# A change to a kernel

A Trainium2 kernel in raw Bass. Each change is traced through the code before it is run; then its result is given, and at the end why.

## The inputs

From the reference program:

~~~python
D_MODEL = 1024
BATCH = 1
SEQ = 512
DEPTH = 2
N_MIXERS = 2
PLE_DIM = 256
ATT_HEADS = 16
ATT_HEAD_DIM = 64
ATT_WIDTH = ATT_HEADS * ATT_HEAD_DIM
QUERY_BLOCK = 128
REC_HEADS = 8
REC_KEY_DIM = 128
REC_VAL_DIM = 128
REC_WIDTH = REC_HEADS * REC_KEY_DIM
REC_VWIDTH = REC_HEADS * REC_VAL_DIM
CHUNK = 64
N_ATT_LAYERS = (DEPTH + 1) // 2
N_REC_LAYERS = DEPTH // 2
EPS = 1e-6
DEPTH_2 = 1
HEAD_DIM = 64
N_HEADS_A = 8
N_HEADS_B = 8
WIDTH_A = N_HEADS_A * HEAD_DIM
WIDTH_B = N_HEADS_B * HEAD_DIM
ROPE_DIM = HEAD_DIM // 4
ROPE_THETA = 500000.0
IDX_HEADS = 8
IDX_DIM = 64
TOPK_MAX = 256
BLOCK_Q = 128
D_FF = 4 * D_MODEL
IN_SPLITS = (WIDTH_A, WIDTH_A, WIDTH_A,
             WIDTH_B, WIDTH_B, WIDTH_B,
             IDX_HEADS * IDX_DIM, IDX_DIM,
             IDX_HEADS,
             D_MODEL, D_MODEL)
IN_COLS = sum(IN_SPLITS)
_drawn_inputs = setup_inputs
def setup_inputs(seed=0):
    out = dict(first_inputs(seed))
    for name, value in second_inputs(seed + 1).items():
        if name != "x":
            out[name + "_2"] = value
    return out
def setup_inputs(seed=0):
    import zlib
    import numpy as np
    out = dict(_drawn_inputs(seed))
    spreads = {}
    factors = {'b_ada_2': 4.807, 'g_post_mix_2': 3.677, 'g_pre_ffn_2': 3.712, 'g_post_ffn_2': 3.82}
    for name, (base, spread) in spreads.items():
        noise = np.random.default_rng([zlib.crc32(name.encode()), seed]).standard_normal(out[name].shape)
        drawn = base * np.exp(spread * noise) if base else spread * noise
        out[name] = __import__('jax').numpy.asarray(drawn.astype(out[name].dtype))
    for name, factor in factors.items():
        out[name] = (out[name] * factor).astype(out[name].dtype)
    return out
~~~

## The kernel

This version passes the check below. Parts that the changes do not touch are left out, as marked.

~~~python
from contextlib import ExitStack
import numpy as np
import concourse.bass as bass
from concourse import mybir
P = 128
T = 512
TT = T // P
D = 1024
KT = D // P
G = 512
HD = 64
NEG = -3.0e38
# ... lines 13 to 15 left out
STK_STEPS = 12
# ... lines 17 to 37 left out
TV = "DDDDAADDADDAA"
# ... lines 39 to 44 left out
STAGES = [
    ("tv0", "AAAA", 2, 0, 0), ("v0", "AAAA", 2, 0, 0), ("fl0", "A", 0, 0, 0), ("q0", "A" * 8, 4, 0, 0), ("ka0", "AAAA", 2, 0, 0),
    ("kb0", "AAAAA", 2, 0, 0), ("ada_c", "A", 0, 0, 0), ("g0", "", 4, 0, 0),
# ... lines 48 to 54 stand in the diff
]
OUT2 = (0, 1, 2, 5)
BASE, WHO, _at = {}, "", [0, 0, 0, 0]
for _name, _who, *_use in STAGES:
    BASE[_name] = tuple(_at)
# ... lines 60 to 68 left out
PRODUCTS = [("B11", "A11", 1), ("T1", "S1", 5), ("B22", "S4", 3), ("T3", "S3", 7), ("B21", "A12", 2), ("T2", "S2", 6), ("T4", "A22", 4)]
LAST_OF_K0, LAST_OF_K1 = 2 * 3 + 1, 2 * 4 + 1
def tiles_done(step):
# ... lines 72 to 77 stand in the diff
    return sum(dense[:t + 2]) // KT
class Chain:
    def __init__(self, eng, sem):
        self.eng, self.sem, self.n = eng, sem, 0
    def mark(self, ins):
        self.n += 1
        ins.then_inc(self.sem, 1)
    def wait(self):
        self.eng.wait_ge(self.sem, self.n)
    def after(self, ins):
        self.mark(ins)
        self.wait()
def build(nc, a):
    ctx = ExitStack()
    with ctx:
# ... lines 93 to 100 left out
        slot = {x: slots[:, 4096 * j:4096 * j + 4096] for j, x in enumerate("ABCD")}
        feat = {x: slot[x][:, :].rearrange("p (k t) -> p k t", k=KT) for x in "ABCD"}
        tok = {x: slot[x][:, :].rearrange("p (t d) -> p t d", t=TT) for x in "ABCD"}
        xh, xl = sb("xh", [P, KT, T], F32R), sb("xl", [P, KT, T], F32R)
        y_at = nc.sbuf_base
        yh = sb("yh", [P, KT, T], F32R)
        yl_at = nc.sbuf_base
        yl = sb("yl", [P, KT, T], F32R)
# ... lines 109 to 121 left out
        ev = sb("ev", [P, 4, T])
        grow_at = nc.sbuf_base
        grow = sb("gain_row", [P, D])
        mask_at = nc.sbuf_base
        mask = sb("causal_mask", [P, T])
        ident = sb("ident", [P, P])
        small = sb("small_columns", [P, P + KT])
        gain0 = small[:, P:P + KT]
        modc, c_col = small[:, 0:48], small[:, 48:56]
        g_mix, g_post_mix, g_ffn, g_post_ffn = (small[:, 56 + 8 * j:64 + 8 * j] for j in range(4))
# ... lines 132 to 138 stand in the diff
        stat = sb("stat", [P, 64])
        stat2 = sb("stat2", [P, 32])
        sel_neg = sb("head_select_neg", [P, 16], F32R)
        m8 = sb("max8", [P, 8])
# ... lines 143 to 149 stand in the diff
        wki_l = nc.alloc_sbuf_tensor_at("w_ki_lo", [P, KT, P], F32R, offset=at["B"] + 8192)
        ki_raw = feat["A"][:, 7, :]
        idx_r = [feat["B"][:, j, :] for j in range(4)]
        x_cols = feat["D"]
        ada_w = [wk[:, 0:4, :], wk[:, 4:8, :], wl[:, 0:4, :]]
        ada_acc = [wl[:, j, :] for j in range(4, 8)] + [ev[:, j, :] for j in range(4)] + [wl[:, j, :] for j in range(4, 8)]
        ada_rows = ada_acc[0]
        msum = stat2[:, 0:32]
        p_cols = slot["C"][:, 0:1024].rearrange("p (k t) -> p k t", k=2)
        junk = [slot["C"][:, 2048 + D * j:3072 + D * j] for j in range(2)]
        mod_rows = slot["C"][0:48, 1024:1152]
        p_h = nc.alloc_sbuf_tensor_at("p_hi", [P, 2, T], F32R, offset=at["D"])
        p_l = nc.alloc_sbuf_tensor_at("p_lo", [P, 2, T], F32R, offset=at["D"] + 4096)
        g_row, s_row = slot["B"][:, 0:D], slot["B"][:, D:2 * D]
        g_row3, s_row3 = slot["A"][:, 0:D], slot["A"][:, D:2 * D]
        wfl = slot["B"][:, 3 * D:4 * D].rearrange("p (k n) -> p k n", k=KT)
# ... lines 166 to 199 left out
            return wk[:, 6 + tile, :] if tile < 2 else feat["A"][:, tile - 2, :]
# ... lines 201 to 212 left out
        ps = ctx.enter_context(nc.psum_tensor("banks", [P, 8, 512], F32))
        w_landed = [sem(f"w_landed{s}") for s in range(SLOTS)]
        w_split, w_ready, w_free = sem("w_split"), sem("w_ready"), sem("w_free")
        bank_full, free = sem("bank_full"), {"A": sem("free_act"), "D": sem("free_dve")}
        ev_free, hi_done = sem("ev_free"), sem("hi_done")
# ... lines 218 to 221 left out
        def sg(name):
            if name not in S:
                S[name] = sem(name)
            return S[name]
        def emptied(n):
            return free[WHO[n]], WHO[:n + 1].count(WHO[n])
        def cols(w, c0, n=G, k0=0, kn=4):
# ... lines 229 to 240 left out
        def by_bank(c, n):
            released[c] = (bank_full, n + 1)
# ... lines 243 to 251 left out
        def by_out_and_ple(l):
# ... lines 253 to 258 left out
            by_bank(BASE[f"pg{l}"][1] + 3, gate_bank(l, 7))
        def by_values(name):
            by_count(BASE[name][1])
            by_bank(BASE[name][1] + 1, BASE[name][0] + TV_V[3])
# ... lines 263 to 266 left out
        by_bank(BASE["kb0"][1] + 1, BASE["kb0"][0] + 4)
# ... lines 268 to 271 left out
        by_groups("fq1", 4)
        by_tiles("g1")
        by_out_and_ple(1)
# ... lines 275 to 281 stand in the diff
        by_tiles("gb2")
        for g in range(4):
            by_bank(BASE["merge2"][1] + g, BASE["merge2"][0] + 4 * g + 3)
        by_groups("outa2", 1)
        by_count(BASE["outb2"][1])
        by_bank(BASE["outb2"][1] + 1, out_bank(2, 3))
        by_count(BASE["norm3"][1])
        by_bank(BASE["norm3"][1] + 1, BASE["norm3"][0] + 9)
        n, c = BASE["ffn"][0], BASE["ffn"][1]
        for i in range(1, 9):
            if i < 8:
                by_group(c, n)
                by_bank(c + 2, n + 4 + LAST_OF_K0)
                by_bank(c + 3, n + 4 + LAST_OF_K1)
                n, c = n + 18, c + 4
            else:
                for g in range(2):
                    by_bank(c + g, n + 4 * g + 3)
# ... lines 300 to 303 left out
        def _(sp):
# ... lines 305 to 318 left out
            def load_beside(w, c0):
                for t in range(4):
                    s = slot_of()
                    sp.dma_start(beside_r[s], cols(w, c0 + t * 256, 256, kn=KT)).then_inc(w_landed[s], 16)
# ... lines 323 to 354 left out
            sp.wait_ge(bank_full, BASE["outb0"][0] + 4)
# ... lines 356 to 397 left out
        def _(pool):
            for c in range(BASE["ffn"][1]):
# ... lines 400 to 405 left out
                if c == BASE["norm3"][1] + 1:
                    for k in range(4):
                        pool.wait_ge(sg("n3_hi"), k + 1)
                        ins = pool.tensor_tensor(wlo[s][:, k, :], raw[s][:, k, :], wh[s][:, k, :].bitcast(F32), ALU.subtract)
# ... lines 410 to 414 left out
                for k in range(kn):
                    ins = pool.tensor_tensor(wlo[s][:, k, :], raw[s][:, k, :], wh[s][:, k, :].bitcast(F32), ALU.subtract)
                ins.then_inc(w_ready, 1)
            rounded, c = [BASE["ffn"][1] - 2], BASE["ffn"][1]
            def whole_chunk(c):
# ... lines 420 to 422 left out
                for k in range(4):
                    ins = pool.tensor_tensor(wlo[s][:, k, :], raw[s][:, k, :], wh[s][:, k, :].bitcast(F32), ALU.subtract)
                ins.then_inc(w_ready, 1)
            def low_of_b(s, n, rounds, made):
                pool.wait_ge(w_split, rounded[0] + rounds)
                pool.wait_ge(sg("t_made"), made)
                for k in range(2):
                    ins = pool.tensor_tensor(by_k_l[s][:, k, n, :], by_k_r[s][:, k, n, :], by_k_h[s][:, k, n, :].bitcast(F32), ALU.subtract)
                ins.then_inc(w_ready, 1)
            def low_of_t(j, rounds, dst, made):
                pool.wait_ge(w_split, rounded[0] + rounds)
                pool.wait_ge(sg("t_made"), made)
                for k in range(2):
                    ins = pool.tensor_tensor(dst[:, k, :], t_raw[j][:, k, :], t_high[j][:, k, :].bitcast(F32), ALU.subtract)
# ... lines 437 to 454 left out
        def _(pe):
            def wait_bank(n):
                if n >= 8:
                    pe.wait_ge(*emptied(n - 8))
            def bank(n):
                return ps[:, n % 8, :]
# ... lines 461 to 471 left out
            def group(n, c, feature_major, act_h=xh, act_l=xl, a0=0, chunks=2, kn=4, ready=None, tile_ready=None, between=None, lows_done=None, skipped=0, gap=0):
                for ch in range(chunks):
                    pe.wait_ge(w_ready, (c - 2 if lows_done is None else lows_done) + ch + 1)
                    for m in range(4):
                        at_bank = n + m + (gap if m else 0)
                        if ch == 0:
                            wait_bank(at_bank)
                            if tile_ready:
                                pe.wait_ge(*tile_ready(m))
                        for k in range(kn):
                            if ready and m == 0:
                                pe.wait_ge(ready[0], ready[1] + 4 * ch + k + 1)
                            mm = three(bank(at_bank), (c + ch) % SLOTS, k, act_h, act_l, a0 + 4 * ch + k, m,
                                       feature_major, ch == 0 and k == 0, ch == chunks - 1 and k == kn - 1)
                        if ch == chunks - 1:
                            mm.then_inc(bank_full, 1 if m else 1 + skipped)
                        elif m == 3:
                            mm.then_inc(w_free, 1)
                        if between:
                            between(ch, m)
# ... lines 492 to 511 left out
            def groups(name, count, kinds, skip=0, **kw):
                n0, c0 = BASE[name][0] + 4 * skip, BASE[name][1] + 2 * skip
# ... lines 514 to 526 left out
            def norm_and_values(name, ready):
                n0, c, _, _ = BASE[name]
# ... lines 529 to 572 left out
            def attention(x, pairs, bias, side, dense, probs, turned, q_of, k_of, v_of, ahead=None):
# ... lines 574 to 576 left out
                def scores(t):
# ... lines 578 to 580 left out
                    for q, c in ATT_ROWS[r]:
                        kw = (q + 1) * P
                        for e, out in enumerate(score_banks(t, c, kw)):
                            hs = slice(HD * e, HD * e + HD)
# ... lines 585 to 589 left out
                def biases(t, q, c):
                    i, r = divmod(t, 3)
                    kw = (q + 1) * P
                    for e, out in enumerate(score_banks(t, c, kw)):
                        hs = slice(HD * e, HD * e + HD)
# ... lines 595 to 674 left out
            def modulation_rows(ch, m):
                n = BASE["ada_r"][0]
                if ch == 1 and m == 0:
# ... lines 678 to 683 left out
                    mm.then_inc(bank_full, 1)
            groups("kb0", 1, True, between=modulation_rows, gap=1)
            n = BASE["ada_c"][0]
            pe.wait_ge(*emptied(BASE["ada_r"][0]))
# ... lines 688 to 691 left out
            mm.then_inc(bank_full, 1)
# ... lines 693 to 696 left out
            def out_and_ple(l):
                groups(f"outa{l}", 1, False, act_h=yh, act_l=yl, ready=(sg("rec_split" if l else "fox_split"), 0),
                       tile_ready=None if l else lambda m: (sg("fox_out"), 8 if m == 3 else 7),
# ... lines 700 to 702 left out
                if l == 1:
# ... lines 704 to 706 left out
                    pe.transpose(bank(n)[:, 0:P], small[:, 0:P], ident[:, :]).then_inc(bank_full, 3)
                groups(f"outb{l}", 1, False, act_h=yh, act_l=yl, skipped=0 if l else 2)
                n0, c0, _, _ = BASE[f"mid{l}"]
                pe.wait_ge(*emptied(BASE[f"pt{l}"][0] + 1))
# ... lines 711 to 744 left out
            pe.drain().then_inc(bank_full, 1)
            n = BASE["outa1"][0]
            pe.wait_ge(*emptied(n - 5))
            pe.sem_inc(sg("rec_full"), 2)
            for i in range(4):
# ... lines 750 to 752 left out
                for s in range(8):
                    if (i, s) == (0, 1):
                        pe.wait_ge(*emptied(n - 2))
                        pe.wait_ge(*emptied(n - 1))
# ... lines 757 to 806 left out
            norm_and_values("tv2", sg("tv2_xn"))
            def permuted(n, m, matrix, src):
                pe.wait_ge(*emptied(m))
                wait_bank(n)
                pe.matmul(bank(n), matrix, src, start=True, stop=True).then_inc(bank_full, 1)
            n, c, _, _ = BASE["qi2"]
            group(n, c, True)
            wait_bank(n + 4)
            pe.wait_ge(sg("ki_split"), 1)
            for k in range(KT):
                pe.matmul(bank(n + 4), wki_h[:, k, :], xh[:, k, :], start=k == 0, stop=False)
# ... lines 818 to 836 stand in the diff
                        pe.wait_ge(w_ready, c + (ch - 1))
                    for k in range(4):
                        mm = three(bank(n), (c + ch) % SLOTS, k, xh, xl, 4 * ch + k, m, False, ch == 0 and k == 0, ch == 1 and k == 3)
# ... lines 840 to 860 stand in the diff
                    pe.wait_ge(sg("stk_sigmoids"), 2 * (t - 1))
                for q, c in STK_ROWS[r]:
                    for e in range(2):
                        hs = slice(HD * e, HD * e + HD)
                        mm = pe.matmul(ps[:, 2 * (t % 2) + e, c:c + (q + 1) * P], feat["D"][hs, i, q * P:q * P + P],
                                       feat["D"][hs, 4 + i, 0:(q + 1) * P], start=True, stop=True)
                        if (q, c) == STK_ROWS[r][-1]:
                            mm.then_inc(sg("stk_z"), 1)
            def stick_turns(t):
                pe.wait_ge(sg("stk_att"), t + 1)
                for e in range(2):
                    for c in range(0, STK_COLS[t % 3], P):
                        tr = pe.transpose(ps[:, 4 + e, c:c + P], stk_att[t % 3][:, e, c:c + P], ident[:, :])
                tr.then_inc(sg("stk_turned"), 1)
            def stick_output(t):
                i, r = divmod(t, 3)
                if r == 0:
                    pe.wait_ge(*((sg("top_out"), 4) if i == 0 else (sg("stk_out"), i)))
                pe.wait_ge(sg("stk_moved"), t + 1)
# ... lines 880 to 888 left out
            def stick_beside(units):
                for _ in range(units):
# ... lines 891 to 895 left out
            attention("top", 4, False, "ga2", TOP_DENSE, top_s, top_p, lambda i: feat["B"][:, i, :], lambda i: feat["B"][:, 4 + i, :],
                      lambda j, hd: tok["C"][:, j, HD * hd:HD * hd + HD], ahead=first_scores)
            stick_beside(STK_AHEAD)
            for t in range(STK_STEPS):
                if t > 0:
                    stick_output(t - 1)
                if t + 2 < STK_STEPS:
                    stick_scores(t + 2)
                stick_beside(STK_DENSE[t][0])
                stick_turns(t)
# ... lines 906 to 916 stand in the diff
            group_by_halves(BASE["outb2"][0], BASE["outb2"][1], xh, xl, last=out_bank(2, 3), ahead_of_last=lambda: turn_rows(0))
            n0, c, _, _ = BASE["norm3"]
            turn_rows(1)
            def half_of(half, m, ch):
                cut, s, w = slice(2 * half * P, 2 * half * P + 2 * P), (c + ch) % SLOTS, slice(m * P, m * P + P)
                out = bank(n0 + 6 + m)[:, cut]
# ... lines 923 to 927 left out
            pe.wait_ge(*emptied(turned_rows(1) + 1))
# ... lines 929 to 934 left out
            pe.wait_ge(*emptied(turned_rows(3) + 1))
            for ch in range(2):
                for m in range(4):
                    mm = half_of(1, m, ch)
                    if ch == 1:
                        mm.then_inc(bank_full, 1)
                    elif m == 3:
                        mm.then_inc(w_free, 1)
            n, c, _, _ = BASE["ffn"]
# ... lines 944 to 951 left out
            for i in range(1, 9):
                if i < 8:
                    group(n, c, True, lows_done=ready)
                    n, c, ready = n + 4, c + 2, ready + 2
                    pe.wait_ge(ev_free, u0 + 4 * i + 4)
                    for j, (w_name, y_name, _) in enumerate(PRODUCTS):
# ... lines 958 to 962 left out
                        for m in range(2):
# ... lines 964 to 969 left out
                            mm.then_inc(bank_full, 1)
                    n, c, ready = n + 14, c + 2, ready + 6
                else:
                    pe.wait_ge(ev_free, u0 + 4 * i + 4)
# ... lines 974 to 976 left out
        def _(act):
            A = Chain(act, act_self)
# ... lines 979 to 986 left out
            def high_after(name, d=0):
                high(BASE[name][1] + d + 2)
            def empty(n, dst, func=ACT.Copy, **kw):
                act.wait_ge(bank_full, n + 1)
                act.activation(dst, ps[:, n % 8, :], func, **kw).then_inc(free["A"], 1)
            def empty_to_ev(n, u, func=ACT.Copy, **kw):
                act.wait_ge(ev_free, u + 1)
                empty(n, ev[:, u % 4, :], func, **kw)
            squares = []
            def square(name, src, total, to=None):
# ... lines 997 to 1000 left out
                act.activation(to, src, ACT.Square, scale=1.0 / 32.0, accum_out=total).then_inc(sg(name + "_squared"), 1)
# ... lines 1002 to 1005 left out
            def root(name, dst, x, bias):
                act.wait_ge(*squares[-1])
                act.activation(dst, x, ACT.Sqrt, bias=bias).then_inc(sg(name + "_root"), 1)
            def square_of_bank(name, n, total):
                act.wait_ge(bank_full, n + 1)
                square(name, ps[:, n % 8, :], total)
            def turned(name, n, t):
                for b in range(2):
                    act.wait_ge(bank_full, n + b + 1)
# ... lines 1015 to 1037 left out
            def out_and_ple(l):
# ... lines 1039 to 1041 left out
                if l == 1:
                    act.wait_ge(sg("post0"), TT)
                    act.dma_start(grow[:, :], a["norm_post"][1].partition_broadcast(P)).then_inc(sg("gain_row_in"), 16)
# ... lines 1045 to 1080 left out
                n0, _, u0, _ = BASE[f"pg{l}"]
# ... lines 1082 to 1113 left out
            def attention(x, pairs, side, dense, probs, turned, emptied, first_tile_early=False, ahead_of_last=None):
# ... lines 1115 to 1134 left out
                for t in range(steps):
# ... lines 1136 to 1139 left out
                    act.activation(turned[:, :, 0:w], ps[:, 4:6, 0:w], ACT.Copy).then_inc(sg(x + "_evac"), 1)
# ... lines 1141 to 1146 left out
            def gate_of_fox(tile):
                g, th = feat["A"][:, tile, :], feat["B"][:, tile, :]
                act.wait_ge(sg("g0_full"), tile + 1)
                act.activation(g, ps[:, 7, :], ACT.Copy, scale=0.5).then_inc(sg("g0_free"), 1)
# ... lines 1151 to 1155 left out
            for k in range(KT):
                act.wait_ge(sg(f"first_in{k if k < 2 else k // 2 + 1}"), 32 if k % 4 < 2 else 16)
                act.activation(xh[:, k, :], x_cols[:, k, :], ACT.Copy, scale=gain0[:, k:k + 1]).then_inc(sg("first_hi"), 1)
# ... lines 1159 to 1162 left out
            act.dma_start(ident[:, :], a["c_ident"]).then_inc(const_in, 16)
            A.after(act.activation(stat[:, 40:48], c_col, ACT.Silu))
            act.sem_inc(sg("c_silu"), 1)
            act.dma_start(wfl, a["c_w_fl"].rearrange("p (k n) -> p k n", k=KT)).then_inc(sg("fl_in"), 16)
            act.dma_start(mask[:, :], a["c_mask"]).then_inc(late_in, 16)
            act.dma_start(grow[:, :], a["norm_post"][0].partition_broadcast(P)).then_inc(sg("gain_row_in"), 16)
# ... lines 1169 to 1185 left out
            act.wait_ge(*emptied(n))
# ... lines 1187 to 1200 left out
            act.wait_ge(bank_full, n + 1)
            act.activation(msum.rearrange("p (i c) -> p c i", c=4), ps[:, n % 8, 0:32].rearrange("p (c i) -> p c i", c=4), ACT.Copy)\
               .then_inc(free["A"], 1)
            high_after("kb0", 1)
            act.sem_inc(sg("g0_free"), 1)
# ... lines 1206 to 1210 left out
            n0, _, u0, _ = BASE["fq1"]
# ... lines 1212 to 1219 left out
            act.dma_start(ev[:, 0, 0:192], a["c_levels"]).then_inc(const_in, 16)
# ... lines 1221 to 1223 left out
            act.sem_inc(sg("g1_free"), 1)
# ... lines 1225 to 1233 left out
            for i in range(4):
# ... lines 1235 to 1256 left out
                act.activation(r, r, ACT.Sqrt, bias=eps, scale=1.0 / P).then_inc(sg("o_root"), 1)
# ... lines 1258 to 1261 left out
                for e in range(2):
                    for j in range(TT):
                        ins = act.activation(tok["D"][:, j, (2 * i + e) * P:(2 * i + e + 1) * P], ps[:, 3 + e, j * P:j * P + P],
                                             ACT.Copy, scale=stat2[:, i * 8 + 4 * e + j:i * 8 + 4 * e + j + 1])
                    ins.then_inc(sg("rec_out"), 1)
            out_and_ple(1)
# ... lines 1268 to 1343 stand in the diff
            act.preload_act_table_set("natural_log_exp_and_others")
            def stick_sigmoid(t, of_z):
                w = STK_COLS[t % 3]
                dst = stk_att[t % 3] if of_z else stk_rest(t)
                act.wait_ge(sg("stk_masked"), t + 1)
                act.activation(dst[:, :, 0:w], ps[:, 2 * (t % 2):2 * (t % 2) + 2, 0:w], ACT.Sigmoid, scale=1.0 if of_z else -1.0)\
                   .then_inc(sg("stk_sigmoids"), 1)
# ... lines 1351 to 1357 left out
            act.sem_inc(sg("gb2_free"), 1)
# ... lines 1359 to 1367 left out
            for t in range(STK_STEPS):
# ... lines 1369 to 1376 left out
                act.activation(stk_turned[:, :, 0:w], ps[:, 4:6, 0:w], ACT.Copy).then_inc(sg("stk_moved"), 1)
# ... lines 1378 to 1387 left out
            n0, _, u0, _ = BASE["merge2"]
            for g in range(4):
                if g == 1:
                    act.wait_ge(sg("gb2_free"), 9)
# ... lines 1392 to 1399 left out
            act.wait_ge(sg("stk_out"), 4)
            act.dma_start(grow[:, :], mods.ap()[2].partition_broadcast(P)).then_inc(sg("gain_row_in"), 16)
# ... lines 1402 to 1435 left out
            act.sem_inc(w_split, 1)
# ... lines 1437 to 1441 left out
            act.dma_start(grow[:, :], mods.ap()[5].partition_broadcast(P)).then_inc(sg("gain_row_in"), 16)
            n, c, u, _ = BASE["norm3"]
# ... lines 1444 to 1447 left out
            n, c, u, _ = BASE["ffn"]
# ... lines 1449 to 1457 left out
            def high_of_y(i):
# ... lines 1459 to 1461 left out
                act.activation(right, ev[:, 2:4, :], ACT.Copy).then_inc(sg("y_hi"), 1)
                act.activation(left, ev[:, 0:2, 0:2 * P], ACT.Copy).then_inc(sg("y_hi"), 1)
# ... lines 1464 to 1493 left out
        def _(dve):
# ... lines 1495 to 1524 left out
                V.mark(dve.tensor_tensor(tok["D"][:, t, cut], h[:, t, cut], g[:, cut], ALU.mult))
# ... lines 1526 to 1538 left out
                    dve.tensor_tensor(tok["B"][:, m, 0:G], ps[:, (n + m) % 8, :], grow[:, 0:G], ALU.mult).then_inc(free["D"], 1)
# ... lines 1540 to 1542 left out
                V.mark(dve.tensor_tensor(tok["B"][:, m, G:D], ps[:, n % 8, :], grow[:, G:D], ALU.mult))
# ... lines 1544 to 1548 left out
                dve.scalar_tensor_tensor(out=h[:, m, :], in0=tok["B"][:, m, :], scalar=stat[:, 12 + m:13 + m], in1=h[:, m, :],
                                         op0=ALU.mult, op1=ALU.add).then_inc(sg(f"post{l}"), 1)
# ... lines 1551 to 1553 left out
            def out_and_ple(l):
                first_half(l)
                dve.wait_ge(sg("p_hi"), l + 1)
                dve.tensor_tensor(p_l[:, :, :], p_cols, p_h[:, :, :].bitcast(F32), ALU.subtract).then_inc(free["D"], 2)
# ... lines 1558 to 1561 left out
                n0, _, u0, _ = BASE[f"pg{l}"]
                name = f"tv{l + 1}"
                g, s_ = g_row, s_row if l else None
                def add_gated(m):
# ... lines 1566 to 1568 left out
                    hh = h[:, t, half * G:half * G + G]
                    V.after(dve.tensor_tensor(e, e, tok["A"][:, t, half * G:half * G + G], ALU.mult))
# ... lines 1571 to 1612 left out
            def attention(x, pairs, strip, probs, output, ahead, gate=None, split=None):
                steps = 3 * pairs
                def maxima(t):
                    for e in range(2):
                        dve.wait_ge(sg(x + "_scores"), 2 * t + (e + 1))
                        for q, c in ATT_ROWS[t % 3]:
                            kw, k = (q + 1) * P, 2 * q + e
# ... lines 1620 to 1722 left out
            dve.sem_inc(sg("fl_split"), 1)
# ... lines 1724 to 1728 left out
            V.wait()
# ... lines 1730 to 1733 left out
            for m in range(TT):
                x, x_h, x_l = (y[:, 4:8, m * P:m * P + P] for y in (x_cols, xh, xl))
                dve.wait_ge(bank_full, BASE["v0"][0] + m + 1)
# ... lines 1737 to 1758 left out
            dve.wait_ge(*emptied(BASE["ada_c"][0]))
            modulation_columns(0, 32, msum)
            n0, _, u0, _ = BASE["fq1"]
            for m in range(8):
                dve.wait_ge(*emptied(n0 + m))
                e = ev[:, (u0 + m) % 4, :]
                V.mark(dve.tensor_scalar(feat["B"][:, m, :], e, lbc[:, 0, m:m + 1], lbc[:, 1, m:m + 1], ALU.mult, ALU.add))
                V.after(dve.tensor_scalar(feat["C"][:, m, :], e, lbc[:, 5, m:m + 1], lbc[:, 0, m:m + 1], ALU.mult, ALU.add))
                dve.sem_inc(ev_free, 1)
# ... lines 1768 to 1773 left out
                dve.sem_inc(sg("f_ready"), 1)
# ... lines 1775 to 1780 left out
            dve.sem_inc(free["D"], 1)
            dve.sem_inc(sg("r_cleared"), 1)
# ... lines 1783 to 1791 left out
                dve.scalar_tensor_tensor(out=feat["B"][:, k, :], in0=ps[:, b, :], scalar=ocol[:, 0:1], in1=gate1(k),
                                         op0=ALU.mult, op1=ALU.mult).then_inc(sg("o_gated"), 1)
            def split_output(k):
                dve.wait_ge(sg("o_gated"), k + 1)
                V.after(dve.tensor_copy(yh[:, k, :], feat["B"][:, k, :]))
                dve.tensor_tensor(yl[:, k, :], feat["B"][:, k, :], yh[:, k, :].bitcast(F32), ALU.subtract).then_inc(sg("rec_split"), 1)
            for i in range(4):
# ... lines 1799 to 1802 left out
                        dve.tensor_tensor(q_[e], q_[e], feat["B"][:, 2 * i + e, :], ALU.mult).then_inc(sg("lev_qk"), 1)
# ... lines 1804 to 1829 left out
                for e in range(2):
                    dve.wait_ge(sg("state_add"), 2 * i + (e + 1))
                    for j in range(TT - 1):
# ... lines 1833 to 1839 left out
                        dve.sem_inc(sg("state"), 1)
# ... lines 1841 to 1845 left out
            for k in range(4, 6):
                split_output(k)
            for e in range(2):
# ... lines 1849 to 1888 stand in the diff
                strip, w = isc[:, KOFF[q]:KOFF[q] + kw], tw[:, 0:kw]
                for r in range(first, last):
                    V.after(dve.max(m8[:, :], w if r else strip))
# ... lines 1892 to 1895 left out
                e = eq[:, 0:kw]
# ... lines 1897 to 1901 left out
                V.after(dve.scalar_tensor_tensor(out=e, in0=strip, scalar=stat[:, 25:26], in1=e, op0=ALU.is_le, op1=ALU.mult))
                V.after(dve.tensor_tensor(w, w, e, ALU.add))
# ... lines 1904 to 1923 stand in the diff
                    stick_mask(0)
                    stick_mask(1)
# ... lines 1926 to 1932 left out
            def stick_products(t):
                w, rest = STK_COLS[t % 3], stk_rest(t)
                dve.wait_ge(sg("stk_sigmoids"), 2 * t + 2)
                for e in range(2):
                    for q, c in STK_ROWS[t % 3]:
# ... lines 1938 to 1940 left out
                        V.mark(dve.tensor_tensor_scan(x, x, x, 1.0, ALU.mult, ALU.bypass))
                V.wait()
# ... lines 1943 to 1945 left out
            def stick_split(i):
                dve.wait_ge(sg("stk_o"), i + 1)
                V.after(dve.tensor_copy(yh[:, i + 4, :], ps[:, 6, :]))
                dve.tensor_tensor(yl[:, i + 4, :], ps[:, 6, :], yh[:, i + 4, :].bitcast(F32), ALU.subtract)\
                   .then_inc(sg("stk_out"), 1)
            for t in range(STK_STEPS):
# ... lines 1952 to 1957 left out
                if t == STK_STEPS - 2:
                    dve.wait_ge(sg("gb2_free"), 3)
                    for j in range(2):
                        dve.tensor_copy(feat["D"][:, 3 + 4 * j, :], ev[:, j, :]).then_inc(sg("gb2_moved"), 1)
            stick_split(3)
            n0, _, u0, s0 = BASE["merge2"]
            for g in range(4):
                for m in range(4):
                    k = 4 * (g // 2) + m
                    dve.wait_ge(*emptied(n0 + 4 * g + m))
# ... lines 1968 to 1972 left out
                        V.after(dve.tensor_tensor(e, e, feat["D"][:, GATE_B[k], :], ALU.mult))
# ... lines 1974 to 1976 left out
                    dve.sem_inc(ev_free, 1)
# ... lines 1978 to 1993 left out
            def squared_relu(n, u):
                for m in range(4):
                    dve.wait_ge(*emptied(n + m))
                    e = ev[:, (u + m) % 4, :]
                    V.mark(dve.tensor_tensor(e, e, e, ALU.mult))
                V.wait()
            def sums_of_y():
# ... lines 2001 to 2004 left out
                V.wait()
                V.after(dve.tensor_tensor(s2, s1, left[:, :, 0:2 * P], ALU.subtract))
                V.after(dve.tensor_tensor(s4, right[:, :, 0:2 * P], s2, ALU.subtract))
                dve.sem_inc(sg("sums_made"), 1)
            def lows_of_y(i):
# ... lines 2010 to 2012 left out
                V.wait()
                dve.sem_inc(ev_free, 4)
            def landed(c):
                dve.wait_ge(w_landed[c % SLOTS], 16 * (c // SLOTS + 1))
            def t_made(ins):
                V.after(ins)
                dve.sem_inc(sg("t_made"), 1)
            squared_relu(n + 6, BASE["norm3"][2])
            n, c, u, s = BASE["ffn"]
            for i in range(1, 8):
# ... lines 2023 to 2034 left out
                if i == 7:
                    dve.sem_inc(sg("sums_made"), 1)
# ... lines 2037 to 2039 left out
                for j, (_, _, p) in enumerate(PRODUCTS):
                    for m in range(2):
                        b, x = n + 2 * j + m, product_sum(p, m)
                        dve.wait_ge(bank_full, b + 1)
                        if i == 1:
                            ins = dve.tensor_copy(x, ps[:, b % 8, :])
                        else:
                            ins = dve.tensor_tensor(x, x, ps[:, b % 8, :], ALU.add)
                        V.mark(ins)
                        dve.wait_ge(dve_self, V.n)
                        dve.sem_inc(free["D"], 1)
                    if i == 7 and 1 <= j < 5:
                        dve.wait_ge(sg("y_hi"), 3 * 7 + j)
                        dve.tensor_tensor(xl[:, j - 1, :], ev[:, j - 1, :], xh[:, j - 1, :].bitcast(F32), ALU.subtract).then_inc(ev_free, 1)
# ... lines 2054 to 2069 left out
                dve.tensor_tensor(y, y, ps[:, (n + m) % 8, :], ALU.add).then_inc(free["D"], 1)
# ... lines 2071 to 2073 left out
                V.after(dve.tensor_tensor(tok["D"][:, t, 0:G], tok["B"][:, t, 0:G], grow[:, 0:G], ALU.mult))
# ... lines 2075 to 2078 left out
                dve.tensor_tensor(y, y, ps[:, (n + m) % 8, :], ALU.add).then_inc(free["D"], 1)
                dve.wait_ge(*emptied(n + m))
                V.mark(dve.tensor_tensor(tok["D"][:, t, G:D], y, grow[:, G:D], ALU.mult))
                dve.wait_ge(sg("post3_root"), t + 1)
                V.after(dve.reciprocal(stat[:, 12 + t:13 + t], stat[:, 12 + t:13 + t]))
                dve.scalar_tensor_tensor(out=h[:, t, :], in0=tok["D"][:, t, :], scalar=stat[:, 12 + t:13 + t], in1=h[:, t, :],
                                         op0=ALU.mult, op1=ALU.add).then_inc(sg("final"), 1)
def constants():
# ... lines 2087 to 2101 left out
    fcos, fsin, perm = np.ones((P, T), np.float32), np.zeros((P, T), np.float32), np.zeros((P, 3, P), np.float32)
# ... lines 2103 to 2146 left out
~~~

## The check

Each version is built for the chip and then run in the instruction-level simulator with its race detector on. The run must end, and the outputs must be finite and agree with the reference within bounds. A version can fail by a data race, a semaphore race, a deadlock, NaN or inf, wrong values, a read of memory that it has not written, or a refusal by the build. The simulator fills memory that was never written with NaN and refuses most reads of bytes that still belong to an earlier tile.

## Change 1, to the kernel above

~~~diff
--- before.py
+++ after.py
@@ -48,7 +48,7 @@
     *out_stages(0, []),
     ("tv1", TV, 2, 0, 0), ("v1", "AAAA", 2, 0, 0), ("fq1", "A" * 16, 8, 8, 0), ("ada_l", "D", 0, 0, 0), ("g1", "", 4, 0, 0),
     *out_stages(1, [("modt", "A", 0, 0, 0)]),
-    ("tv2", TV, 2, 0, 0), ("qi2", "AAAAAAADDDAA", 2, 4, 0), ("vb2", "AAAAAAA" * 4, 2, 0, 0), ("qka2", "A" * 8, 4, 0, 0),
+    ("tv2", TV, 2, 0, 0), ("qi2", "AAAAADDD", 2, 0, 0), ("vb2", "AAAAAAA" * 4, 2, 0, 0), ("qka2", "A" * 8, 4, 0, 0),
     ("b2", "A" * 8, 4, 0, 0), ("ga2", "", 4, 0, 0), ("gb2", "", 4, 0, 0), ("merge2", "A" * 16, 4, 16, 8),
     ("outa2", "DDDD", 2, 0, 0), ("outb2", "DDDDDD", 2, 0, 0), ("norm3", "DDDDDDAAAA", 2, 4, 0),
     ("ffn", ("AAAA" + "D" * 14) * 7 + "D" * 8, 30, 28, 0),
@@ -72,6 +72,10 @@
     return (STK_AHEAD + sum(a + b for a, b in STK_DENSE[:step + 1])) // KT
 def gate_bank(l, m):
     return BASE[f"tv{l + 1}"][0] + TV_G if m == 7 else BASE[f"pg{l}"][0] + m
+def values_bank(m):
+    return BASE["vb2"][0] + (0, 1, 8, 15)[m]
+def index_bank(m, j):
+    return BASE["vb2"][0] + (2, 9, 16, 22)[m] + j
 def rows_of_steps(t):
     return 8 * (t // 3) + ATT_COUNT[t % 3]
 def tiles_behind(dense, t):
@@ -132,7 +136,7 @@
         lb_in = small[:, 88:104].rearrange("p (l k) -> p l k", l=2)
         ocol, bfc, sel, eps = small[:, 104:105], small[:, 105:106], small[:, 106:122], small[:, 122:123]
         mods = nc.dram_tensor("mod_rows", (6, D), F32)
-        straight, swapped, turned_by_rope = (nc.dram_tensor(x, (2, P, T), F32) for x in ("rope_straight", "rope_swapped", "rope_turned"))
+        straight, swapped, turned_by_rope = (nc.dram_tensor(x, (3, P, T), F32) for x in ("rope_straight", "rope_swapped", "rope_turned"))
         def rows_of_heads(x, g, hh, f, n):
             return x.ap()[g].rearrange("(m e f) t -> e f m t", e=2, f=16)[hh, f:f + n]
         lbc = sb("lb_cols", [P, 6, KT])
@@ -143,7 +147,7 @@
         one_in_32 = sb("one_in_32", [P, 34])
         perm = slot["D"][:, 3072:3200]
         rope = [slot["D"][:, 2048:2560], slot["D"][:, 2560:3072]]
-        rope_rows = [slot["D"][:, 3584:4096], slot["A"][:, 0:T]]
+        rope_rows = [slot["D"][:, 3584:4096], grow[:, 512:1024]]
         dup, perm_dup = slot["D"][:, 3200:3328], slot["D"][:, 3328:3456]
         wki = slot["B"][:, 2 * D:3 * D].rearrange("p (k n) -> p k n", k=KT)
         wki_h = nc.alloc_sbuf_tensor_at("w_ki_hi", [P, KT, P], F32R, offset=at["B"] + 12288)
@@ -275,7 +279,7 @@
         by_values("tv2")
         by_groups("qi2", 1)
         by_count(BASE["vb2"][1])
-        by_bank(BASE["vb2"][1] + 1, BASE["vb2"][0] + 21)
+        by_bank(BASE["vb2"][1] + 1, values_bank(3))
         by_groups("qka2", 2)
         by_groups("b2", 2)
         by_tiles("ga2")
@@ -818,19 +822,16 @@
                 pe.matmul(bank(n + 4), wki_h[:, k, :], xl[:, k, :], start=False, stop=False)
                 mm = pe.matmul(bank(n + 4), wki_l[:, k, :], xh[:, k, :], start=False, stop=k == KT - 1)
             mm.then_inc(bank_full, 1)
-            pe.wait_ge(sg("rope_in"), 48)
-            permuted(n + 5, n, perm, ev[:, 0, :])
-            permuted(n + 6, n + 1, perm, ev[:, 1, :])
-            permuted(n + 7, n + 4, dup, ki_raw)
-            permuted(n + 8, n + 4, perm_dup, ki_raw)
-            wait_bank(n + 9)
+            pe.wait_ge(sg("rope_in"), 80)
+            permuted(n + 5, n + 4, dup, ki_raw)
+            permuted(n + 6, n + 4, perm_dup, ki_raw)
+            wait_bank(n + 7)
             for t in range(TT):
-                mm = pe.transpose(bank(n + 9)[:, t * P:t * P + P], ki_raw[:, t * P:t * P + P], ident[:, :])
+                mm = pe.transpose(bank(n + 7)[:, t * P:t * P + P], ki_raw[:, t * P:t * P + P], ident[:, :])
             mm.then_inc(bank_full, 1)
-            permuted(n + 10, n + 2, perm, ev[:, 2, :])
-            permuted(n + 11, n + 3, perm, ev[:, 3, :])
-            n, c, _, _ = BASE["vb2"]
-            for m in range(TT):
+            c = BASE["vb2"][1]
+            def values(m):
+                n = values_bank(m)
                 wait_bank(n)
                 for ch in range(2):
                     if m == 0:
@@ -840,21 +841,29 @@
                     if ch == 0 and m == TT - 1:
                         mm.then_inc(w_free, 1)
                 mm.then_inc(bank_full, 1)
-                pe.wait_ge(sg("roped"), 1)
-                pe.wait_ge(ev_free, BASE["qi2"][2] + 5 + m)
+            def index_scores(m):
                 for q in range(1, TT):
                     kw = (q + 1) * P
                     for e in range(2):
-                        wait_bank(n + 2 * q + e - 1)
+                        wait_bank(index_bank(m, 2 * q - 2 + e))
                     for e in range(2):
                         hs = slice(HD * e, HD * e + HD)
-                        pe.matmul(bank(n + 2 * q + e - 1)[:, 0:kw], feat["A"][hs, m, q * P:q * P + P], ki_raw[hs, 0:kw],
+                        pe.matmul(bank(index_bank(m, 2 * q - 2 + e))[:, 0:kw], feat["A"][hs, m, q * P:q * P + P], ki_raw[hs, 0:kw],
                                   start=True, stop=True).then_inc(bank_full, 1)
-                n += 7
+            values(0)
+            values(1)
+            pe.wait_ge(sg("roped"), 1)
+            pe.wait_ge(sg("rope_back"), 32)
+            index_scores(0)
+            values(2)
+            index_scores(1)
+            values(3)
+            index_scores(2)
+            index_scores(3)
             groups("qka2", 2, True)
             groups("b2", 2, True)
             all_banks_free("merge2")
-            pe.wait_ge(sg("rope_back"), 64)
+            pe.wait_ge(sg("rope_back"), 96)
             def stick_scores(t):
                 i, r = divmod(t, 3)
                 if t >= 2:
@@ -906,11 +915,12 @@
                 stick_beside(STK_DENSE[t][1])
             stick_output(STK_STEPS - 1)
             n0, c0, _, _ = BASE["merge2"]
-            def banks_of_stick(m):
-                return {5: (sg("stk_moved"), STK_STEPS), 6: (sg("stk_out"), 4), 7: (sg("gb2_free"), 9),
-                        0: (sg("stk_sigmoids"), 2 * STK_STEPS)}[(n0 + m) % 8]
+            def banks_of_stick(n):
+                b = n % 8
+                return (sg("stk_sigmoids"), 2 * STK_STEPS) if b < 4 else {4: (sg("stk_moved"), STK_STEPS), 5: (sg("stk_out"), 4),
+                                                                        6: (sg("stk_out"), 4), 7: (sg("gb2_free"), 9)}[b]
             for g in range(4):
-                group(n0 + 4 * g, c0 + g, True, act_h=yh, act_l=yl, a0=4 * (g % 2), chunks=1, tile_ready=banks_of_stick if g == 0 else None)
+                group(n0 + 4 * g, c0 + g, True, act_h=yh, act_l=yl, a0=4 * (g % 2), chunks=1, tile_ready=(lambda m: banks_of_stick(n0 + 4 * g + m)) if g < 2 else None)
             groups("outa2", 1, False, ready=(sg("merged"), 0))
             def turn_rows(t):
                 turn(turned_rows(t), t, tok["D"], (sg("norm3_xn"), t + 1))
@@ -1268,76 +1278,89 @@
             act.dma_start(rope[0], a["c_cos"]).then_inc(sg("rope_in"), 16)
             act.dma_start(rope[1], a["c_sin"]).then_inc(sg("rope_in"), 16)
             act.dma_start(slot["D"][:, 3072:3456], a["c_perm"]).then_inc(sg("rope_in"), 16)
+            act.dma_start(rope_rows[0], a["c_cos_rows"]).then_inc(sg("rope_in"), 16)
+            act.dma_start(rope_rows[1], a["c_sin_rows"]).then_inc(sg("rope_in"), 16)
+            def rope_tiles(g):
+                return feat["A"][:, 0:4, :] if g == 0 else feat["B"][:, 4 * g - 4:4 * g, :]
             def rope_out(g):
                 for hh in range(2):
-                    act.dma_start(rows_of_heads(straight, g, hh, 0, 16), feat["B"][HD * hh:HD * hh + 16, 4 * g:4 * g + 4, :])\
+                    act.dma_start(rows_of_heads(straight, g, hh, 0, 16), rope_tiles(g)[HD * hh:HD * hh + 16])\
                        .then_inc(sg("rope_out"), 16)
                     for f in (0, 8):
-                        act.dma_start(rows_of_heads(swapped, g, hh, f, 8), feat["B"][HD * hh + 8 - f:HD * hh + 16 - f, 4 * g:4 * g + 4, :])\
+                        act.dma_start(rows_of_heads(swapped, g, hh, f, 8), rope_tiles(g)[HD * hh + 8 - f:HD * hh + 16 - f])\
                            .then_inc(sg("rope_out"), 16)
             def rope_rows_back(g):
                 act.wait_ge(sg("rope_out"), 96 * (g + 1))
                 for j, x in enumerate((straight, swapped)):
-                    act.dma_start(ev[:, 2 * g + j, :], x.ap()[g]).then_inc(sg("rope_rows"), 16)
+                    act.dma_start(ev[:, 2 * (g % 2) + j, :], x.ap()[g]).then_inc(sg("rope_rows"), 16)
             def roped_out(g):
                 act.wait_ge(sg("roped"), g + 2)
-                act.dma_start(turned_by_rope.ap()[g], ev[:, 2 * g, :]).then_inc(sg("roped_out"), 16)
+                act.dma_start(turned_by_rope.ap()[g], ev[:, 2 * (g % 2), :]).then_inc(sg("roped_out"), 16)
             def roped_back(g):
                 act.wait_ge(sg("roped_out"), 16 * (g + 1))
                 for hh in range(2):
-                    act.dma_start(feat["B"][HD * hh:HD * hh + 16, 4 * g:4 * g + 4, :], rows_of_heads(turned_by_rope, g, hh, 0, 16))\
+                    act.dma_start(rope_tiles(g)[HD * hh:HD * hh + 16], rows_of_heads(turned_by_rope, g, hh, 0, 16))\
                        .then_inc(sg("rope_back"), 16)
             def rope_group(g, scale, between):
-                n = BASE["qka2"][0] + 4 * g
-                high_after("qka2", 2 * g)
+                n = BASE["qka2"][0] + 4 * g - 4
+                high_after("qka2", 2 * g - 2)
                 for m in range(4):
-                    empty(n + m, feat["B"][:, 4 * g + m, :], scale=scale)
+                    empty(n + m, feat["B"][:, 4 * g - 4 + m, :], scale=scale)
                     if m == 0:
                         between()
-                high_after("qka2", 2 * g + 1)
+                high_after("qka2", 2 * g - 1)
                 act.wait_ge(*emptied(n + 3))
                 rope_out(g)
-            n, _, u, _ = BASE["qi2"]
+            n = BASE["qi2"][0]
             high_after("qi2", 0)
             for m in range(4):
-                empty_to_ev(n + m, u + m)
+                empty(n + m, feat["A"][:, m, :])
+            act.wait_ge(*emptied(n + 3))
+            act.wait_ge(ev_free, BASE["qka2"][2] + 4)
+            rope_out(0)
             empty(n + 4, ki_raw)
+            rope_rows_back(0)
             high_after("qi2", 1)
-            for m, b in enumerate((5, 6, 10, 11)):
-                empty(n + b, feat["A"][:, m, :])
-            n = BASE["vb2"][0]
-            for m in range(TT):
-                empty(n + 7 * m, tok["C"][:, m, G:D])
-                if m == 1:
-                    high_after("vb2", 0)
+            roped_out(0)
+            roped_back(0)
+            def relu_scores(m):
                 for j in range(6):
                     b = 6 * m + j
                     if b >= 4:
                         act.wait_ge(sg("idx_acc"), b - 3)
-                    act.wait_ge(bank_full, n + 7 * m + j + 2)
+                    i = index_bank(m, j)
+                    act.wait_ge(bank_full, i + 1)
                     kw = (j // 2 + 2) * P
-                    act.activation(idx_r[b % 4][:, 0:kw], ps[:, (n + 7 * m + j + 1) % 8, 0:kw], ACT.Relu).then_inc(free["A"], 1)
+                    act.activation(idx_r[b % 4][:, 0:kw], ps[:, i % 8, 0:kw], ACT.Relu).then_inc(free["A"], 1)
+            def values_out(m):
+                empty(values_bank(m), tok["C"][:, m, G:D])
+            values_out(0)
+            values_out(1)
+            high_after("vb2", 0)
+            relu_scores(0)
+            values_out(2)
+            relu_scores(1)
+            values_out(3)
+            relu_scores(2)
+            relu_scores(3)
             high_after("vb2", 1)
             act.wait_ge(sg("idx_acc"), 24)
-            act.dma_start(rope_rows[0], a["c_cos_rows"]).then_inc(sg("rope_in"), 16)
-            act.dma_start(rope_rows[1], a["c_sin_rows"]).then_inc(sg("rope_in"), 16)
-            act.wait_ge(ev_free, BASE["qka2"][2] + 4)
-            rope_group(0, HD ** -0.5, lambda: None)
-            rope_group(1, 1.0, lambda: rope_rows_back(0))
-            roped_out(0)
+            rope_group(1, HD ** -0.5, lambda: None)
+            rope_group(2, 1.0, lambda: rope_rows_back(1))
+            roped_out(1)
             high_after("b2", 0)
             for m in range(4):
                 empty(BASE["b2"][0] + m, feat["D"][:, m, :], scale=HD ** -0.5)
                 if m == 0:
-                    roped_back(0)
-                    rope_rows_back(1)
+                    roped_back(1)
+                    rope_rows_back(2)
             high_after("b2", 1)
-            roped_out(1)
+            roped_out(2)
             high_after("b2", 2)
             for m in range(4):
                 empty(BASE["b2"][0] + 4 + m, feat["D"][:, 4 + m, :])
                 if m == 0:
-                    roped_back(1)
+                    roped_back(2)
             high_after("b2", 3)
             act.dma_start(strict_neg, a["c_strict"]).then_inc(const_in, 16)
             act.sem_inc(sg("ga2_free"), 1)
@@ -1849,40 +1872,36 @@
                 gate_output(3, e, (2, 5)[e])
                 split_output(6 + e)
             out_and_ple(1)
-            dve.wait_ge(sg("rope_in"), 48)
-            def rope_tile(n, u, dst):
-                dve.wait_ge(*emptied(n))
-                e = ev[:, u % 4, :]
-                V.mark(dve.tensor_tensor(dst, dst, rope[1], ALU.mult))
-                V.mark(dve.tensor_tensor(e, e, rope[0], ALU.mult))
-                V.wait()
-                V.after(dve.tensor_tensor(dst, dst, e, ALU.add))
-                dve.sem_inc(ev_free, 1)
-            n, _, u, _ = BASE["qi2"]
-            ki_sin, turned = feat["A"][:, 4, :], ps[:, (n + 9) % 8, :].rearrange("p (t c) -> p t c", t=TT)
-            dve.wait_ge(bank_full, n + 10)
-            V.mark(dve.tensor_tensor(ki_raw, ps[:, (n + 7) % 8, :], rope[0], ALU.mult))
-            V.mark(dve.tensor_tensor(ki_sin, ps[:, (n + 8) % 8, :], rope[1], ALU.mult))
+            dve.wait_ge(sg("rope_in"), 80)
+            n = BASE["qi2"][0]
+            ki_sin, turned = feat["A"][:, 4, :], ps[:, (n + 7) % 8, :].rearrange("p (t c) -> p t c", t=TT)
+            def rope_of_group(g):
+                r, w = ev[:, 2 * (g % 2), :], ev[:, 2 * (g % 2) + 1, :]
+                dve.wait_ge(sg("rope_rows"), 32 * (g + 1))
+                V.mark(dve.tensor_tensor(r, r, rope_rows[0], ALU.mult))
+                V.after(dve.tensor_tensor(w, w, rope_rows[1], ALU.mult))
+                dve.tensor_tensor(r, r, w, ALU.add).then_inc(sg("roped"), 1)
+            dve.wait_ge(bank_full, n + 8)
+            V.mark(dve.tensor_tensor(ki_raw, ps[:, (n + 5) % 8, :], rope[0], ALU.mult))
+            V.mark(dve.tensor_tensor(ki_sin, ps[:, (n + 6) % 8, :], rope[1], ALU.mult))
             V.after(dve.tensor_scalar(stat2[:, 0:32].rearrange("p (t h) -> p t h", t=TT), turned[:, :, 64:72], ISCALE, None, ALU.mult))
             dve.sem_inc(free["D"], 3)
             V.after(dve.tensor_tensor(ki_raw, ki_raw, ki_sin, ALU.add))
             dve.sem_inc(sg("roped"), 1)
+            rope_of_group(0)
             def index_sums(m):
                 for j in range(6):
                     b, q, hh = 6 * m + j, j // 2 + 1, 2 * m + j % 2
                     kw = (q + 1) * P
                     strip = isc[:, KOFF[q]:KOFF[q] + kw]
-                    dve.wait_ge(*emptied(BASE["vb2"][0] + 7 * m + j + 1))
+                    dve.wait_ge(*emptied(index_bank(m, j)))
                     V.after(dve.scalar_tensor_tensor(out=strip, in0=idx_r[b % 4][:, 0:kw],
                                                      scalar=stat2[:, 8 * q + hh:8 * q + hh + 1],
                                                      in1=mask[:, 384 - q * P:512] if hh == 0 else strip,
                                                      op0=ALU.mult, op1=ALU.add))
                     dve.sem_inc(sg("idx_acc"), 1)
-            for m, b in enumerate((5, 6, 10, 11)):
-                rope_tile(n + b, u + m, feat["A"][:, m, :])
-                if m > 0:
-                    index_sums(m - 1)
-            index_sums(3)
+            for m in range(TT):
+                index_sums(m)
             tw, eq = slot["A"][:, 1024:1536], slot["A"][:, 1536:2048]
             def choose(q, first=0, last=TOPK // 8):
                 kw = (q + 1) * P
@@ -1904,20 +1923,13 @@
                 V.after(dve.tensor_scalar(strip, w, 1.0, -NEG, ALU.subtract, ALU.mult))
             V.after(dve.tensor_copy(isc[:, 0:P], mask[:, 384:512]))
             choose(1)
-            def rope_of_group(g):
-                r, w = ev[:, 2 * g, :], ev[:, 2 * g + 1, :]
-                dve.wait_ge(sg("rope_rows"), 32 * (g + 1))
-                V.mark(dve.tensor_tensor(r, r, rope_rows[0], ALU.mult))
-                V.after(dve.tensor_tensor(w, w, rope_rows[1], ALU.mult))
-                dve.tensor_tensor(r, r, w, ALU.add).then_inc(sg("roped"), 1)
-            dve.wait_ge(sg("rope_in"), 80)
             choose(2)
-            rope_of_group(0)
+            rope_of_group(1)
             choose(3, 0, 12)
-            rope_of_group(1)
+            rope_of_group(2)
             choose(3, 12)
             dve.wait_ge(*emptied(BASE["merge2"][0] - 1))
-            dve.wait_ge(sg("rope_back"), 64)
+            dve.wait_ge(sg("rope_back"), 96)
             def last_strip(part):
                 if part == 3:
                     dve.wait_ge(const_in, 64)
~~~

### Trace

1. The hunks in order.
 - STAGES: `qi2` goes from 12 banks and 4 ev units to 8 banks (`AAAAADDD`) and 0 units. Later bank numbers fall by 4 and later ev numbers by 4.
 - `values_bank` and `index_bank` are new offsets inside the 28 banks of `vb2`.
 - The DRAM tensors `rope_*` grow to 3 planes.
 - `rope_rows[1]` moves from slot A to `grow[:, 512:1024]`.
 - The release of `vb2` chunk 1 moves to `values_bank(3)`.
 - PE: `qi2` products and the order in `vb2`; waits on `rope_in`, `roped` and `rope_back`.
 - PE: `banks_of_stick` now serves g = 0 and 1.
 - ACT: index q goes through the DRAM rope as group 0; q and k become groups 1 and 2.
 - DVE: `rope_tile` goes away and `rope_of_group` moves up; the last `rope_back` count is 96.

2. Do the `vb2` offsets cover 0..27 once, in PE order? PE issues values 0 (0), values 1 (1), scores 0 (2..7), values 2 (8), scores 1 (9..14), values 3 (15), scores 2 (16..21), scores 3 (22..27). Each number appears once and in ascending order, so `bank_full >= i + 1` names the right product. ACT empties in the same order: `values_out(0)`, `values_out(1)`, `relu_scores(0)`, `values_out(2)`, and so on. `emptied` therefore counts correctly.

3. Bank reuse in `vb2`, with V its base. Values 0 waits on V-8 = `qi2` bank 0, an ACT bank. Scores 0 use V+2..V+7 and wait on `qi2` 2..7, of which 5..7 are `D` and receive `dve.sem_inc(free["D"], 3)`. Values 2 (V+8) waits on V, which `values_out(0)` frees. Scores 3 (V+22..27) wait on V+14..19: the last relu of scores 1, values 3, and the first four of scores 2. All are emptied earlier in ACT's order than anything waiting on scores 3.

4. Can the rope chain of group 0 lock? ACT empties banks n..n+3 into A tiles 0..3, waits on its own count and on all ev freed, then issues six DMAs (96). It empties n+4 into `ki_raw` and waits for `rope_out` 96. Two row loads follow (32). PE makes n+5, n+6 and n+7 once n+4 is emptied. DVE waits `bank_full, n + 8`, increments `roped` to 1, then waits for 32 rows and increments to 2. ACT's `roped_out(0)` waits for 2, and `roped_back(0)` gives `rope_back` 32. PE reaches that wait only after values 0 and 1, which need just ACT's earlier empties and the `high_after("qi2", 1)` issued before `roped_out(0)`. The chain has no cycle.

5. Does `high_after("vb2", 0)`, now ahead of the first relu, need a weight slot that only values 3 frees? In the passing order it stood after values 1 and before relu 1, while values 3 came after scores 2. A dependence on the `w_free` of values 3 would already have locked there, so that chunk needs an older release. `high_after("vb2", 1)` comes after every relu, when values 3 is done. The release `values_bank(3)` waits for n+16, the last read of chunk 1.

6. Counts across groups. `roped` is 1 for ki and then 2, 3, 4; `roped_out(g)` waits g+2. `rope_out` waits are 96, 192 and 288. Group 2's DMAs go out only after `rope_rows_back(1)` has waited for 192, so no partial count is shared. `rope_rows` reaches 32, 64 and 96, each pair issued after the earlier group's chain. `rope_back` reaches 96, and PE's wait for 32 comes before group 1 can start because ACT waits `idx_acc` 24 first. No other increment can meet that wait.

7. ev buffers: group 0 uses 0 and 1, group 1 uses 2 and 3, group 2 uses 0 and 1 again. Before `rope_rows_back(2)`, ACT has seen `roped` 2 (DVE's reads of both are over) and `roped_out` 16 (the outgoing DMA has landed). The Trainium skill, on DMA, says only the full completion count proves landing; these waits use it. Removing four ev units removes exactly the four `ev_free` increments of `rope_tile`, and modulo 4 nothing shifts.

8. A tiles 0..3. The outgoing reads complete before the return writes, because `rope_out` 96 is waited on the issuing engine. PE reads after `rope_back` 32. The rows are 0:16 and 64:80 of a `[P, 4, T]` view; `(m e f)` with 4·2·16 = 128 fits the plane. `ki_sin` is tile 4 and `ki_raw` tile 7, both disjoint. `tw` and `eq` overwrite tiles 2 and 3 only after `index_sums(3)`, whose relu inputs came from finished matmuls.

9. `rope_rows[0]` is D 3584:4096, now loaded with the other tables. It is D tile 7, overwritten by the last b2 output, after `roped_out(2)` has waited for `roped` 4, so DVE has finished. At the start, token 3's second half of `tok["D"]` must have been transposed. The old load into 3072:3456 touched only the first half. ACT's `turned` waits for both banks of a token, but its call for token 3 is in left-out lines; completion there looks implied, not printed.

10. `rope_rows[1]` in `grow`: earlier readers are the post-norm products of layer 1, before h is final and so before ACT can turn the normalised rows. The next printed writer of `grow[:, 512:1024]` follows `stk_out` 4. A tensor may share `grow_at`, and its allocation is left out, so that remains a risk.

11. The bank shift at merge2. The old map covered 5, 6, 7, 0, so n0 % 8 was 5 and is now 1. g = 0 takes 1, 2, 3, 4 and g = 1 takes 5, 6, 7, 0. Banks 1..3 wait for 24 sigmoids and bank 4 for the last `stk_moved`. Does g = 1 read `yh` tiles 4..7 too early? Its first bank is 5, mapped to `stk_out` 4, which DVE increments after the last split. g = 0 reads tiles 0..3, covered by `top_out` 4 in `stick_output`. Bank 7 waits `gb2_free` 9. The lambda over `g` is called inside its own trip.

12. Does g = 0 going ahead block anything? DVE's `stick_split(3)` and ACT's moves do not depend on merge2, so PE's waits are met. Later stages index with `% 8`; their printed code has no fixed bank.

13. Operands: DVE's ki products take one PSUM input each, and `rope_of_group` uses SBUF only. Arithmetic: the swapped rows take 8..16 and then 0..8 per head with the row tables, the path q and k already use; group 1 keeps scale `HD ** -0.5` and index q has none, as before.

14. Weighing: every printed chain closes. The riskiest new access is the early table load into `grow[:, 512:1024]` and D tile 7. Reads afterwards are closed by `dve.wait_ge(sg("rope_in"), 80)`, while the earlier users sit partly in left-out lines. The bank rotation at merge2 is closed by the entry for bank 5. The forecast is a pass, with a data race on those table buffers as the main alternative.

Verdict before the run: it passes the check (chance of passing: 82 in 100).

### Result

The version passed the check.

## Why change 1 passed

A near version failed with a semaphore race:

~~~text
SemaphoreRace: PE (I-5863) waits for semaphore $174 rope_in >= 48, which can be met by Activation (I-10589) (incremented it to 16), Activation (I-10590) (incremented it to 32), Activation (I-10591) (incremented it to 48) and also by Activation (I-10591) (incremented it to 48), Activation (I-10592) (incremented it to 64), Activation (I-10593) (incremented it to 80): on hardware the wait may pass after either.
~~~

From that version to this one:

~~~diff
--- before.py
+++ after.py
@@ -823,5 +823,5 @@
                 mm = pe.matmul(bank(n + 4), wki_l[:, k, :], xh[:, k, :], start=False, stop=k == KT - 1)
             mm.then_inc(bank_full, 1)
-            pe.wait_ge(sg("rope_in"), 48)
+            pe.wait_ge(sg("rope_in"), 80)
             permuted(n + 5, n + 4, dup, ki_raw)
             permuted(n + 6, n + 4, perm_dup, ki_raw)
@@ -918,5 +918,5 @@
             def banks_of_stick(n):
                 b = n % 8
-                return (sg("stk_sigmoids"), 2 * STK_STEPS) if b < 4 else {4: (sg("stk_moved"), STK_STEPS), 5: (sg("stk_moved"), STK_STEPS),
+                return (sg("stk_sigmoids"), 2 * STK_STEPS) if b < 4 else {4: (sg("stk_moved"), STK_STEPS), 5: (sg("stk_out"), 4),
                                                                         6: (sg("stk_out"), 4), 7: (sg("gb2_free"), 9)}[b]
             for g in range(4):
~~~

The riskiest edit moves the loads of `rope_rows[0]` and `rope_rows[1]` up beside `rope[0]`, `rope[1]` and the `c_perm` table. All five DMAs add 16 to `rope_in`, with no wait printed between them, and 5 × 16 = 80. PE needs the `c_perm` bytes for `dup` and `perm_dup`, so it must wait for the whole sum: `pe.wait_ge(sg("rope_in"), 80)`. DVE does the same.

The near version kept 48. Its message names PE I-5863 and shows 48 reachable through Activation I-10589 to I-10591, or with increments of I-10591 to I-10593. The Trainium skill's page on DMA gives the rule: DMAs in flight that share a semaphore can fill each other's count, and one issuing engine gives no completion order. In the old kernel the two row tables were loaded only after `act.wait_ge(sg("idx_acc"), 24)`. That count needs the index scores, which PE issues after its wait for 48, so only three loads could meet it.

The near version also differed at bank 5, with `stk_moved` in place of `stk_out` 4. `merge2` now starts at bank 1, so g = 1 opens at bank 5 and reads `yh` tiles 4 to 7, which `stick_split` writes. The `stk_out` entry orders that read; the near run's message does not name it, so what the other entry would do is not shown.

The trace in hindsight. The forecast was right, but the near version's fault was barely tested. Step 6 recounts `rope_out`, `rope_rows`, `roped` and `rope_back` and omits `rope_in`; step 14 quotes only DVE's wait for 80, as a guard on data, without asking whether a partial count was possible. Step 11 did reach the other differing line, the bank 5 entry. Step 9 rested on the left-out `turned` calls, step 10 on the left-out allocations near `grow_at`, and step 5 on an inference about an older release. The pass settles the doubts of steps 9 and 10 and the possible lock of step 5 for this build and simulator run; the chip was not run.

To carry over. When DMA loads are moved up beside others on the same semaphore, add up every increment that can be in flight and check that each wait on it, on every engine, asks for the full sum, leaving out only increments that are ordered after that wait or after the increments it counts.
